# A change to a kernel

A Trainium2 kernel in Tile. Each change is traced through the code before it is run; then its result is given, and at the end why.

## The inputs

From the reference program:

~~~python
D_MODEL = 2048
BATCH = 1
SEQ = 512
DEPTH = 1
MIX_WIDTH = D_MODEL
ATTN_WIDTH = MIX_WIDTH // 2
REC_WIDTH = MIX_WIDTH - ATTN_WIDTH
N_ATTN_HEADS = 8
V_HEAD_DIM = ATTN_WIDTH // N_ATTN_HEADS
QK_NOPE_DIM = 128
QK_ROPE_DIM = 64
QK_HEAD_DIM = QK_NOPE_DIM + QK_ROPE_DIM
Q_LORA_RANK = 512
KV_LORA_RANK = 256
ROPE_THETA = 10000.0
Q_BLOCK = 128
N_REC_HEADS = 8
REC_HEAD_DIM = REC_WIDTH // N_REC_HEADS
CONV_WIDTH = 4
LRU_C = 8.0
N_PEER_HEADS = 8
PEER_TOPK = 16
N_KEYS = 128
N_EXPERTS = N_KEYS * N_KEYS
PEER_QUERY_DIM = 256
PEER_HALF = PEER_QUERY_DIM // 2
TOKEN_CHUNK = 128
EPS = 1e-6
OFF_CQ = 0
OFF_CKV = OFF_CQ + Q_LORA_RANK
OFF_KR = OFF_CKV + KV_LORA_RANK
OFF_XR = OFF_KR + QK_ROPE_DIM
OFF_YG = OFF_XR + REC_WIDTH
IN_COLS = OFF_YG + REC_WIDTH
kernel_name = "hymba_mla_rglru_peer_layer"
~~~

The reference program's inputs, by name, type and shape:

~~~text
x: float32 [1, 512, 2048]
positions: int32 [1, 512]
mix_norm_g: float32 [1, 2048]
w_in: float32 [1, 2048, 2880]
q_norm_g: float32 [1, 512]
w_uq: float32 [1, 512, 1536]
kv_norm_g: float32 [1, 256]
w_ukv: float32 [1, 256, 2048]
q_head_norm_g: float32 [1, 192]
k_head_norm_g: float32 [1, 192]
conv_w: float32 [1, 4, 1024]
conv_b: float32 [1, 1024]
w_rgate: float32 [1, 8, 128, 128]
b_rgate: float32 [1, 1024]
w_igate: float32 [1, 8, 128, 128]
b_igate: float32 [1, 1024]
lru_lambda: float32 [1, 1024]
attn_out_norm_g: float32 [1, 1024]
rec_out_norm_g: float32 [1, 1024]
w_out: float32 [1, 2048, 2048]
ffn_norm_g: float32 [1, 2048]
peer_w_q: float32 [1, 2048, 2048]
peer_keys_1: float32 [1, 8, 128, 128]
peer_keys_2: float32 [1, 8, 128, 128]
peer_u: float32 [1, 16384, 2048]
peer_v: float32 [1, 16384, 2048]
~~~

## The kernel

This version passes the check below. Parts that the changes do not touch are left out, as marked.

~~~python
import math
import numpy as np
import concourse.bass as bass
import concourse.tile as tile
from concourse import mybir
F32 = mybir.dt.float32
F32R = mybir.dt.float32r
BF = mybir.dt.bfloat16
I32 = mybir.dt.int32
U32 = mybir.dt.uint32
AF = mybir.ActivationFunctionType
OP = mybir.AluOpType
AX = mybir.AxisListType
PSUM = bass.MemoryType.PSUM
DRAM = bass.MemoryType.DRAM
S, D = 512, 2048
KT = D // 128
EPS = 1e-6
NTT = S // 128
# ... lines 20 to 25 stand in the diff
K_ID, K_PERM, K_SEL, K_SELR, K_SELK, K_IOTA, K_INVF, K_SGN, K_I16 = 0, 128, 256, 271, 286, 294, 422, 423, 424
NCST = 440
def body(tc, nc, d, dbg=None):
    v, s, g, pe, sy = nc.vector, nc.scalar, nc.gpsimd, nc.tensor, nc.sync
    stop = d.get("stop")
    stk = []
    def pool(name, bufs=1, **kw):
        cm = tc.tile_pool(name=name, bufs=bufs, **kw)
        p = cm.__enter__()
        stk.append((p, cm))
        return p
    def close(p):
        i = [q is p for q, _ in stk].index(True)
# ... lines 39 to 47 stand in the diff
    sy.dma_start(vec, d["vec"])
    ident = cst[:, K_ID:K_ID + 128]
# ... lines 50 to 76 stand in the diff
        pe.matmul(out, al, bh, start=False, stop=stop)
    def rsqrt(out, ssq, n, tmp):
# ... lines 79 to 137 stand in the diff
    krb = krd.tile([64, S], F32, name="krb")
    sy.dma_start(krb, kr[:64])
    lam = vec[:, C_LAM:C_LAM + 8]
    lt = xp.tile([128, 8, 8], F32, name="lt")
    s.activation(lt[:, 0], lam, AF.Abs)
    s.activation(lt[:, 1], lt[:, 0], AF.Exp, scale=-1.0)
    v.tensor_scalar(lt[:, 2], lt[:, 1], 2.0, None, op0=OP.add)
# ... lines 145 to 148 left out
    for n in range(17, 0, -2):
        v.tensor_tensor(lt[:, 4], lt[:, 4], lt[:, 3], op=OP.mult)
        v.tensor_scalar(lt[:, 4], lt[:, 4], 2.0 / n, None, op0=OP.add)
    v.tensor_tensor(lt[:, 4], lt[:, 4], lt[:, 2], op=OP.mult)
    v.tensor_scalar(lt[:, 5], lam, -1.0, 0.0, op0=OP.mult, op1=OP.max)
    v.tensor_tensor(lt[:, 5], lt[:, 5], lt[:, 4], op=OP.add)
    spn = xp.tile([128, 8], F32, name="spn")
# ... lines 156 to 169 stand in the diff
        pgs = []
        for i in range(2):
            h = 2 * hp + i
            ps = proj(6 + h)
            v.tensor_tensor(xpad[:, i, 3:], ps, rb, op=OP.mult)
            v.tensor_scalar(xc[:, i, :], xpad[:, i, 0:S], col(C_CW + h), col(C_CB + h), op0=OP.mult, op1=OP.add)
            for j in range(1, 4):
                v.scalar_tensor_tensor(xc[:, i, :], xpad[:, i, j:j + S], col(C_CW + 8 * j + h), xc[:, i, :],
                                       op0=OP.mult, op1=OP.add)
            pr, pi = bank(), bank()
            pe.matmul(pr, wg[:, 2 * i, :], xc[:, i, :], start=True, stop=True)
            pe.matmul(pi, wg[:, 2 * i + 1, :], xc[:, i, :], start=True, stop=True)
            pgs.append((pr, pi))
            py = proj(14 + h)
            v.tensor_tensor(yg[:, i, :], py, rb, op=OP.mult)
# ... lines 185 to 192 left out
        v.tensor_tensor(gi, gi, xc, op=OP.mult)
        v.tensor_tensor(xc, ga, ga, op=OP.mult)
        for i in range(2):
            v.scalar_tensor_tensor(th[:, i, :], xc[:, i, :], 1.0, th[:, i, :], op0=OP.add, op1=OP.mult)
        s.activation(th, th, AF.Sqrt)
        v.tensor_tensor(gi, gi, th, op=OP.mult)
        s.activation(yg, yg, AF.Gelu)
        for i in range(2):
            h = 2 * hp + i
            v.tensor_tensor_scan(xc[:, i, :], ga[:, i, :], gi[:, i, :], 0.0, op0=OP.mult, op1=OP.add)
            v.tensor_tensor(xc[:, i, :], xc[:, i, :], yg[:, i, :], op=OP.mult)
            s.activation(MBH[:, h, :], xc[:, i, :], AF.Copy, scale=col(C_GB + h))
            v.scalar_tensor_tensor(MBL[:, h, :], xc[:, i, :], col(C_GB + h), MBH[:, h, :].bitcast(F32),
                                   op0=OP.mult, op1=OP.subtract)
            if h == 0:
                s.activation(sqB, xc[:, i, :], AF.Square)
# ... lines 209 to 241 stand in the diff
            pe.matmul(ps[:, t:t + 1], sq[:, t * 128:(t + 1) * 128], ones[:, 0:1], start=True, stop=True)
        r = cp.tile([128, NTT], F32, name=name)
# ... lines 244 to 270 stand in the diff
    pos = ang.bitcast(I32)
    sy.dma_start(pos, d["pos"].to_broadcast([128, S]))
    v.tensor_copy(sinT, pos)
    v.tensor_scalar(sinT, sinT, cst[:, K_INVF:K_INVF + 1], None, op0=OP.mult)
    MAGIC = 12582912.0
    v.tensor_scalar(ang, sinT, 1.0 / (2 * math.pi), MAGIC, op0=OP.mult, op1=OP.add)
    v.tensor_scalar(ang, ang, -MAGIC, None, op0=OP.add)
    c3 = 0.00193500518798828125
    for c in (6.25, 0.03125, c3, 2 * math.pi - 6.28125 - c3):
        v.scalar_tensor_tensor(sinT, ang, -c, sinT, op0=OP.mult, op1=OP.add)
    v.tensor_scalar(sinT, sinT, 3.1415925, -3.1415925, op0=OP.min, op1=OP.max)
    s.activation(cosT, sinT, AF.Abs)
    v.tensor_scalar(cosT, cosT, -1.0, math.pi / 2, op0=OP.mult, op1=OP.add)
    s.activation(cosT, cosT, AF.Sin)
    s.activation(sinT, sinT, AF.Sin)
    v.tensor_scalar(sinT, sinT, cst[:, K_SGN:K_SGN + 1], None, op0=OP.mult)
    perm = cst[:, K_PERM:K_PERM + 128]
    def rope(out, x):
        ps = bank()
        pe.matmul(ps, perm, x, start=True, stop=True)
        v.tensor_tensor(ang, ps, sinT, op=OP.mult)
        v.tensor_tensor(out, x, cosT, op=OP.mult)
        v.tensor_tensor(out, out, ang, op=OP.add)
    kr2 = ap.tile([128, S], F32, name="qrx", bufs=2)
    sy.dma_start(kr2[0:64], krb)
    sy.dma_start(kr2[64:128], krb)
    krsq = ap.tile([128, S], F32, name="krsq")
    s.activation(krsq[:64], kr2[:64], AF.Square)
# ... lines 299 to 340 stand in the diff
                    v.tensor_scalar(t_, ps, col(C_QHN), None, op0=OP.mult)
                    tile_sq(ps, sel(i))
                    qn.append(t_)
                else:
                    t_ = ap.tile([128, S], F32, name="qrx", bufs=2)
                    v.tensor_scalar(t_, ps, col(C_QHR), None, op0=OP.mult)
                    j = 2 * (i - 4)
                    tile_sq(ps, cst[:, K_SELR + 7 - j:K_SELR + 15 - j])
# ... lines 349 to 360 stand in the diff
            kn.append(t_)
        pe.matmul(ssq[:8], cst[:64, K_SELK:K_SELK + 8], krsq[:64], start=False, stop=True)
        rr = ap.tile([128, S], F32, name="rr", bufs=1)
        rr2 = ap.tile([128, S], F32, name="sq", bufs=2)
        rsqrt(rr[:8], ssq[:8], 192, rr2[:8])
        rq = ap.tile([128, NTT, 8], F32, name="rq", bufs=2)
        pq = bank()
# ... lines 368 to 374 stand in the diff
            v.tensor_tensor(kn[i], kn[i], ps, op=OP.mult)
        for j in range(2):
            ps = bank()
            for i in range(2):
                pe.matmul(ps[i * 64:(i + 1) * 64],
                          ident[:8, 4 + 2 * j + i:5 + 2 * j + i].to_broadcast([8, 64]), rr[:8], start=True, stop=True)
# ... lines 381 to 387 stand in the diff
            P = ap.tile([128, 1280], F32, name="P", bufs=2)
            for b in range(NTT):
                n = (b + 1) * 128
                qs = slice(b * 128, (b + 1) * 128)
                ps = bank()
                pe.matmul(ps[:, :n], qn[i][:, qs], kn[i][:, :n], start=True, stop=False)
                pe.matmul(ps[:, :n], qr[i // 2][b0:b0 + 64, qs], krh[i // 2][b0:b0 + 64, :n], start=False, stop=False)
                pe.matmul(ps[:, n - 128:n], identb, maskb, start=False, stop=True)
                sm = ap.tile([128, 4], F32, name="sm", bufs=8)
                v.tensor_reduce(sm[:, 0:1], ps[:, :n], axis=AX.X, op=OP.max)
                v.tensor_scalar(sm[:, 1:2], sm[:, 0:1], rq[:, b, i:i + 1], -1.0, op0=OP.mult, op1=OP.mult)
                Pb = P[:, offs[b]:offs[b] + n]
# ... lines 400 to 405 stand in the diff
                c0 = kb * 128
                for b in range(kb, NTT):
# ... lines 408 to 416 stand in the diff
            else:
                sq = ap.tile([128, S], F32, name="sq", bufs=2)
                s.activation(sq, po, AF.Square)
# ... lines 420 to 426 stand in the diff
            close(stk[-1][0])
        return
    xgp = pool("xg")
# ... lines 430 to 439 stand in the diff
    s2 = fp.tile([128, 4 * NTT], F32, name="s2")
    r2 = fp.tile([128, NTT], F32, name="r2")
    r2t = fp.tile([128, NTT], F32, name="r2t")
    for t in range(NTT):
        for j in range(4):
            jk = bank()
            s.activation(jk, acc[:, t, j * 512:(j + 1) * 512], AF.Square, accum_out=s2[:, 4 * t + j:4 * t + j + 1])
        v.tensor_reduce(r2t[:, t:t + 1], s2[:, 4 * t:4 * t + 4], axis=AX.X, op=OP.add)
# ... lines 448 to 474 stand in the diff
        vals = []
        for hf in range(2):
# ... lines 477 to 487 stand in the diff
            for t in range(NTT):
                ts = slice(t * 128, (t + 1) * 128)
                pe.matmul(sc[:, ts], qT[:, ts], keys[:, m, :], start=True, stop=True)
# ... lines 491 to 497 stand in the diff
                v.match_replace(mr, vv[:, t, 0:8], sc[:, ts], -3e38)
                v.max(vv[:, t, 8:16], mr)
                v.max_index(ix[:, m, 8:16], vv[:, t, 8:16], mr)
            vals.append(vv)
        for t in range(NTT):
            cand = tk.tile([128, 256], F32, name="cand", bufs=2)
# ... lines 504 to 510 stand in the diff
            v.max(tv[:, h, 8:16], cand)
# ... lines 512 to 518 stand in the diff
        for sd in range(2):
            au = tk.tile([128, 128], U32, name="au")
            if sd == 0:
                v.tensor_scalar(au, tp.rearrange("p h k -> p (h k)"), 4, None, op0=OP.logical_shift_right)
            else:
                v.tensor_scalar(au, tp.rearrange("p h k -> p (h k)"), 15, None, op0=OP.bitwise_and)
            af = tk.tile([128, 128], F32, name="af")
            v.tensor_copy(af, au)
            eq = tk.tile([128, 128, 16], BF, name="eq")
            v.tensor_tensor(eq, af[:, :, None].to_broadcast([128, 128, 16]),
                            i16[:, None, :].to_broadcast([128, 128, 16]), op=OP.is_equal)
# ... lines 530 to 532 left out
            e = tk.tile([128, 128], F32, name=f"ef{sd}")
            v.tensor_reduce(e, eq, axis=AX.X, op=OP.add)
            ef.append(e)
        gg = tk.tile([128, 8, 16], F32, name="gg")
        v.tensor_tensor(gg, tv, tv[:, :, 0:1].to_broadcast([128, 8, 16]), op=OP.subtract)
        s.activation(gg, gg, AF.Exp)
        gs = tk.tile([128, 8], F32, name="gs")
        v.tensor_reduce(gs, gg, axis=AX.X, op=OP.add)
        v.reciprocal(gs, gs)
        v.tensor_tensor(gg, gg, gs[:, :, None].to_broadcast([128, 8, 16]), op=OP.mult)
        gf = gg.rearrange("p h k -> p (h k)")
        if t == 0:
            v.scalar_tensor_tensor(E0, ef[0], 128.0, ef[1], op0=OP.mult, op1=OP.add)
# ... lines 546 to 649 stand in the diff
    c = np.ascontiguousarray
    x = a["x"][0]
    o = {"xn": c(x), "xT": c(x.T.reshape(KT, 128, S).transpose(1, 0, 2)), "pos": c(a["positions"])}
    w = a["w_in"][0]
    wm = np.concatenate([w[:, :768], w[:, 832:]], axis=1)
    o["win"] = c(wm.reshape(2, 8, 128, 22, 128).transpose(3, 2, 0, 1, 4)).reshape(22, 128, 2, 1024)
    o["wkr"] = c(w[:, 768:832].reshape(KT, 128, 64).transpose(1, 0, 2)).reshape(128, 1024)
    wuq = a["w_uq"][0].reshape(4, 128, 8, 192)
    tl = []
    for hb in range(2):
        hs = range(4 * hb, 4 * hb + 4)
        m = [wuq[:, :, h, :128] for h in hs]
        m += [np.concatenate([wuq[:, :, 4 * hb + 2 * j, 128:], wuq[:, :, 4 * hb + 2 * j + 1, 128:]], axis=-1)
              for j in range(2)]
        tl.append(np.stack(m))
# ... lines 665 to 718 left out
~~~

## The check

Each version is built for the chip and then run in the instruction-level simulator with its race detector on. The run must end, and the outputs must be finite and agree with the reference within bounds. A version can fail by a data race, a semaphore race, a deadlock, NaN or inf, wrong values, a read of memory that it has not written, or a refusal by the build. The simulator fills memory that was never written with NaN and refuses most reads of bytes that still belong to an earlier tile. Tile gives a tile its slot at its first write; tiles of one tag take their slots in the order in which the code first writes them, while other ready work may be reordered; a deadlock over slots is found when the kernel is built.

## Change 1, to the kernel above

~~~diff
--- before.py
+++ after.py
@@ -20,6 +20,8 @@
 NBLK = 128
 GRP = 4
 TD = S - 128
+PARK = 40
+TPJ = 12
 C_MIX, C_QN, C_KVN, C_QHN, C_QHR, C_KHN, C_KHR = 0, 16, 20, 22, 23, 24, 25
 C_CW, C_CB, C_BR, C_BI, C_LAM, C_GA, C_GB = 26, 58, 66, 74, 82, 90, 98
 NVEC = 106
@@ -39,9 +41,12 @@
         cm = stk.pop(i)[1]
         cm.__exit__(None, None, None)
     cp = pool("const")
-    st = pool("stream")
-    bigp = pool("big")
+    base = pool("base")
     accp = pool("acc")
+    acc = accp.tile([128, NTT, D], F32, name="acc")
+    pp = pool("psum", bufs=8, space=PSUM)
+    def bank():
+        return pp.tile([128, 512], F32, name="ps")
     cst = cp.tile([128, NCST], F32, name="cst")
     sy.dma_start(cst, d["cst"])
     vec = cp.tile([128, NVEC], F32, name="vec")
@@ -50,27 +55,86 @@
     ones = cp.tile([128, 128], F32, name="ones")
     v.memset(ones, 1.0)
     identb = cp.tile([128, 128], BF, name="identb")
-    v.tensor_copy(identb, ident)
     maskb = cp.tile([128, 128], BF, name="maskb")
-    jp = cp.tile([128, 128], F32, name="jp")
-    g.iota(jp, pattern=[[1, 128]], base=0, channel_multiplier=-1, allow_small_or_imprecise_dtypes=True)
-    v.tensor_scalar(maskb, jp, 0.0, -1e30, op0=OP.is_gt, op1=OP.mult)
+    iotab = cp.tile([128, 128], BF, name="iotab")
     def col(c):
         return vec[:, c:c + 1]
-    BIGH = bigp.tile([128, KT, S], F32R, name="BIGH")
-    BIGL = bigp.tile([128, KT, S], F32R, name="BIGL")
-    acc = accp.tile([128, NTT, D], F32, name="acc")
-    def load(src, n=1024):
-        raw = st.tile([128, 1024], F32, name="raw", bufs=3)
-        sy.dma_start(raw[:, :n], src)
-        return raw
-    def split(src, n=1024):
-        raw = load(src, n)
-        hi = st.tile([128, 1024], F32R, name="hi", bufs=2)
-        lo = st.tile([128, 1024], F32R, name="lo", bufs=2)
-        s.activation(hi[:, :n], raw[:, :n], AF.Copy)
-        v.tensor_tensor(lo[:, :n], raw[:, :n], hi[:, :n].bitcast(F32), op=OP.subtract)
+    order = []
+    for m in range(6):
+        order += [("win", m, 0), ("win", m, 1)]
+    order.append(("wkr",))
+    for h in range(8):
+        order += [("win", 6 + h, 0), ("win", 6 + h, 1), ("win", 14 + h, 0), ("win", 14 + h, 1)]
+    for hb in range(2):
+        order += [("wv", hb)] + [("wuq", hb, u) for u in range(3)] + [("wuk", hb)]
+        order += [("wo", dc, 4 + u) for dc in (2 * hb, 2 * hb + 1) for u in range(4)]
+    order += [("wo", dc, u) for dc in range(4) for u in range(4)]
+    order += [("wq", m, 0, u) for m in range(16) for u in range(2)]
+    order = [(k[0], k[1], k[3]) if k[0] == "wq" else k for k in order]
+    JOBS = [("S", b) for b in range(PARK)]
+    for gi in range(PARK // GRP, NBLK // GRP + 1):
+        for i in range(GRP):
+            if gi < NBLK // GRP:
+                JOBS.append(("S", gi * GRP + i))
+            if gi > PARK // GRP:
+                JOBS.append(("V", gi - 1, i))
+    for gi in range(PARK // GRP):
+        for i in range(4):
+            JOBS.append(("V", gi, i))
+    for j in JOBS:
+        if j[0] == "S":
+            order += [("ud", j[1], 0), ("ud", j[1], 1)]
+        else:
+            order += [("vd", j[1], j[2], 0), ("vd", j[1], j[2], 1)]
+    pools = [base]
+    live = {id(base): 0}
+    limit = [0]
+    ready, nxt, used, last = {}, [0], [0], [None]
+    def unit_src(key):
+        if key[0] in ("win", "wq"):
+            return d[key[0]][key[1], :, key[2]]
+        a = d[key[0]]
+        for i in key[1:]:
+            a = a[i]
+        return a
+    def emit_next():
+        ps = pools if nxt[0] < limit[0] else pools[:1]
+        ps = [p for p in ps if live[id(p)] < 2]
+        if nxt[0] >= len(order) or not ps:
+            return False
+        key = order[nxt[0]]
+        nxt[0] += 1
+        p = min(ps, key=lambda p: live[id(p)])
+        live[id(p)] += 1
+        raw = p.tile([128, 1024], F32, name="raw", bufs=2)
+        sy.dma_start(raw, unit_src(key))
+        hi = p.tile([128, 1024], F32R, name="hi", bufs=2)
+        lo = p.tile([128, 1024], F32R, name="lo", bufs=2)
+        s.activation(hi, raw, AF.Copy)
+        v.tensor_tensor(lo, raw, hi.bitcast(F32), op=OP.subtract)
+        ready[key] = (hi, lo, p)
+        return True
+    def need(*key):
+        assert order[used[0]] == key, (order[used[0]], key)
+        if last[0] is not None:
+            live[id(last[0])] -= 1
+        while emit_next():
+            pass
+        used[0] += 1
+        hi, lo, last[0] = ready.pop(key)
         return hi, lo
+    def open_extra(name, until):
+        p = pool(name)
+        pools.append(p)
+        live[id(p)] = 0
+        limit[0] = order.index(until) if until else len(order)
+        return p
+    def close_extra(p):
+        pools.remove(p)
+        assert all(r[2] is not p for r in ready.values())
+        if last[0] is p:
+            last[0] = None
+        close(p)
     def mm3(out, ah, al, bh, bl, start, stop):
         pe.matmul(out, ah, bh, start=start, stop=False)
         pe.matmul(out, ah, bl, start=False, stop=False)
@@ -79,59 +143,65 @@
         v.tensor_scalar(tmp, ssq, 1.0 / n, EPS, op0=OP.mult, op1=OP.add)
         s.activation(tmp, tmp, AF.Sqrt)
         v.reciprocal(out, tmp)
-    pp = pool("psum", bufs=8, space=PSUM)
-    def bank():
-        return pp.tile([128, 512], F32, name="ps")
     MBp = pool("MB")
     MBH = MBp.tile([128, 8, S], F32R, name="MBH")
     MBL = MBp.tile([128, 8, S], F32R, name="MBL")
+    sqB = MBp.tile([128, S], F32, name="sqB")
+    xbig = pool("xbig")
+    XH = xbig.tile([128, KT, S], F32R, name="XH")
+    XL = xbig.tile([128, KT, S], F32R, name="XL")
+    ex = open_extra("ex0", ("wv", 0))
     xp = pool("xp")
+    sl = acc.rearrange("p t (a c) -> p (t a) c", c=512)
+    craw, kr, rb = sl[:, 0:6, :], sl[:, 6, :], sl[:, 7, :]
     for i in range(8):
-        raw = load(d["xT"][:, 2 * i:2 * i + 2, :])
+        raw = xp.tile([128, 1024], F32, name="xs", bufs=2)
+        sy.dma_start(raw, d["xT"][:, 2 * i:2 * i + 2, :])
         for j in range(2):
             k = 2 * i + j
             xs = raw[:, j * 512:(j + 1) * 512]
-            s.activation(BIGH[:, k, :], xs, AF.Copy, scale=col(C_MIX + k))
-            v.scalar_tensor_tensor(BIGL[:, k, :], xs, col(C_MIX + k), BIGH[:, k, :].bitcast(F32),
+            s.activation(XH[:, k, :], xs, AF.Copy, scale=col(C_MIX + k))
+            v.scalar_tensor_tensor(XL[:, k, :], xs, col(C_MIX + k), XH[:, k, :].bitcast(F32),
                                    op0=OP.mult, op1=OP.subtract)
-    ssx = cp.tile([128, 2 * NTT], F32, name="ssx")
+        if i in (0, 1):
+            emit_next()
+    v.tensor_copy(identb, ident)
+    v.tensor_copy(iotab, cst[:, K_IOTA:K_IOTA + 128])
+    jp = xp.tile([128, 128], F32, name="jp")
+    g.iota(jp, pattern=[[1, 128]], base=0, channel_multiplier=-1, allow_small_or_imprecise_dtypes=True)
+    v.tensor_scalar(maskb, jp, 0.0, -1e30, op0=OP.is_gt, op1=OP.mult)
+    def proj(m):
+        ps = bank()
+        for hf in range(2):
+            hi, lo = need("win", m, hf)
+            for k in range(8):
+                kk = hf * 8 + k
+                mm3(ps, hi[:, k * 128:(k + 1) * 128], lo[:, k * 128:(k + 1) * 128], XH[:, kk, :], XL[:, kk, :],
+                    kk == 0, kk == KT - 1)
+        return ps
+    ps0 = proj(0)
+    ssx = xp.tile([128, 2 * NTT], F32, name="ssx")
     for t in range(NTT):
-        sy.dma_start(acc[:, t, :], d["xn"][t * 128:(t + 1) * 128, :])
         for j in range(2):
-            jk = bank()
-            jk2 = bank()
-            s.activation(jk, acc[:, t, j * 1024:j * 1024 + 512], AF.Square, accum_out=ssx[:, 2 * t + j:2 * t + j + 1])
-            sb = xp.tile([128, 1], F32, name="sb", bufs=2)
-            s.activation(jk2, acc[:, t, j * 1024 + 512:j * 1024 + 1024], AF.Square, accum_out=sb)
-            v.tensor_tensor(ssx[:, 2 * t + j:2 * t + j + 1], ssx[:, 2 * t + j:2 * t + j + 1], sb, op=OP.add)
-    rx = cp.tile([128, NTT], F32, name="rx")
-    rt = cp.tile([128, NTT], F32, name="rt")
+            raw = xp.tile([128, 1024], F32, name="xs", bufs=2)
+            sy.dma_start(raw, d["xn"][t * 128:(t + 1) * 128, j * 1024:(j + 1) * 1024])
+            s.activation(raw, raw, AF.Square, accum_out=ssx[:, 2 * t + j:2 * t + j + 1])
+    rx = xp.tile([128, NTT], F32, name="rx")
+    rt = xp.tile([128, NTT], F32, name="rt")
     v.tensor_reduce(rt, ssx.rearrange("p (t j) -> p t j", j=2), axis=AX.X, op=OP.add)
     rsqrt(rx, rt, D, rt)
-    rb = xp.tile([128, S], F32, name="rb")
     pb = bank()
     for t in range(NTT):
         pe.matmul(pb[:, t * 128:(t + 1) * 128], rx[:, t:t + 1].to_broadcast([128, 128]), ident,
                   start=True, stop=True)
     v.tensor_copy(rb, pb)
-    def proj(m):
-        ps = bank()
-        for hf in range(2):
-            hi, lo = split(d["win"][m, :, hf])
-            for k in range(8):
-                kk = hf * 8 + k
-                mm3(ps, hi[:, k * 128:(k + 1) * 128], lo[:, k * 128:(k + 1) * 128], BIGH[:, kk, :], BIGL[:, kk, :],
-                    kk == 0, kk == KT - 1)
-        return ps
-    craw = xp.tile([128, 6, S], F32, name="craw")
     for m in range(6):
-        ps = proj(m)
+        ps = proj(m) if m else ps0
         v.tensor_tensor(craw[:, m, :], ps, rb, op=OP.mult)
-    kr = xp.tile([128, S], F32, name="kr")
     krp = bank()
-    hi, lo = split(d["wkr"])
+    hi, lo = need("wkr")
     for k in range(KT):
-        mm3(krp[:64], hi[:, k * 64:(k + 1) * 64], lo[:, k * 64:(k + 1) * 64], BIGH[:, k, :], BIGL[:, k, :],
+        mm3(krp[:64], hi[:, k * 64:(k + 1) * 64], lo[:, k * 64:(k + 1) * 64], XH[:, k, :], XL[:, k, :],
             k == 0, k == KT - 1)
     v.tensor_tensor(kr[:64], krp[:64], rb[:64], op=OP.mult)
     krd = pool("krd", space=DRAM)
@@ -156,14 +226,10 @@
     spp = xp.tile([128, 8], F32, name="spp")
     v.tensor_scalar(spn, lt[:, 5], -8.0, None, op0=OP.mult)
     v.tensor_scalar(spp, lt[:, 5], 8.0, None, op0=OP.mult)
-    sqB = MBp.tile([128, S], F32, name="sqB")
     for hp in range(4):
         xpad = xp.tile([128, 2, S + 3], F32, name="xpad", bufs=1)
         v.memset(xpad[:, :, 0:3], 0.0)
-        xc = xp.tile([128, 2, S], F32, name="xc", bufs=1)
-        ga = xp.tile([128, 2, S], F32, name="ga", bufs=1)
-        gi = xp.tile([128, 2, S], F32, name="gi", bufs=1)
-        th = xp.tile([128, 2, S], F32, name="th", bufs=1)
+        xc, ga, gi, th = (sl[:, 8 + 2 * i:10 + 2 * i, :] for i in range(4))
         yg = xp.tile([128, 2, S], F32, name="yg", bufs=1)
         wg = xp.tile([128, 4, 128], F32, name="wg", bufs=2)
         sy.dma_start(wg, d["wg"][:, hp])
@@ -209,33 +275,31 @@
             else:
                 s.activation(th[:, i, :], xc[:, i, :], AF.Square)
                 g.tensor_tensor(sqB, sqB, th[:, i, :], op=OP.add)
-    for lo_, n, cb in ((0, 4, C_QN), (4, 2, C_KVN)):
-        ps = bank()
-        for i in range(n):
-            if i % 2 == 0:
-                sq2 = xp.tile([128, 2, S], F32, name="th", bufs=1)
-            sq = sq2[:, i % 2, :]
-            s.activation(sq, craw[:, lo_ + i, :], AF.Square)
-            pe.matmul(ps, ones, sq, start=i == 0, stop=i == n - 1)
-        rcs = xp.tile([128, 2, S], F32, name="yg", bufs=1)
-        rc = rcs[:, 0, :]
-        rsqrt(rc, ps, 128 * n, rcs[:, 1, :])
-        for i in range(n):
-            c = craw[:, lo_ + i, :]
-            v.scalar_tensor_tensor(c, c, col(cb + i), rc, op0=OP.mult, op1=OP.mult)
-            s.activation(BIGH[:, lo_ + i, :], c, AF.Copy)
-            v.tensor_tensor(BIGL[:, lo_ + i, :], c, BIGH[:, lo_ + i, :].bitcast(F32), op=OP.subtract)
-    if dbg == "x":
-        for i in range(14):
-            tmp = xp.tile([128, 2, S], F32, name="th", bufs=1)[:, 0, :]
-            a, b = (BIGH[:, i, :], BIGL[:, i, :]) if i < 6 else (MBH[:, i - 6, :], MBL[:, i - 6, :])
-            v.tensor_tensor(tmp, a.bitcast(F32), b.bitcast(F32), op=OP.add)
-            sy.dma_start(d["dbg"][:, i, :], tmp)
-        while stk:
-            close(stk[-1][0])
-        return
-    close(krd)
+        if hp == 0:
+            for lo_, n, cb in ((0, 4, C_QN), (4, 2, C_KVN)):
+                ps = bank()
+                for i in range(n):
+                    sq = xp.tile([128, S], F32, name="yg2", bufs=2)
+                    s.activation(sq, craw[:, lo_ + i, :], AF.Square)
+                    pe.matmul(ps, ones, sq, start=i == 0, stop=i == n - 1)
+                rc = xp.tile([128, S], F32, name="yg2", bufs=2)
+                rc2 = xp.tile([128, S], F32, name="yg2", bufs=2)
+                rsqrt(rc, ps, 128 * n, rc2)
+                for i in range(n):
+                    c = craw[:, lo_ + i, :]
+                    v.scalar_tensor_tensor(c, c, col(cb + i), rc, op0=OP.mult, op1=OP.mult)
     close(xp)
+    close_extra(ex)
+    close(xbig)
+    cap = pool("cap")
+    CAH = cap.tile([128, 10, S], F32R, name="CAH")
+    CAL = cap.tile([128, 10, S], F32R, name="CAL")
+    for i in range(6):
+        s.activation(CAH[:, i, :], craw[:, i, :], AF.Copy)
+        v.tensor_tensor(CAL[:, i, :], craw[:, i, :], CAH[:, i, :].bitcast(F32), op=OP.subtract)
+    for t in range(NTT):
+        sy.dma_start(acc[:, t, :], d["xn"][t * 128:(t + 1) * 128, :])
+    ap = pool("attn")
     def cols_rsqrt(sq, name):
         ps = bank()
         for t in range(NTT):
@@ -244,27 +308,26 @@
         r2 = cp.tile([128, NTT], F32, name=name + "t")
         rsqrt(r, ps[:, :NTT], 1024, r2)
         return r
-    def out_proj(mh, ml, c0, r):
-        for dc in range(4):
-            pss = [bank() for _ in range(NTT)]
-            for u in range(4):
-                hi, lo = split(d["wo"][dc, c0 // 2 + u])
-                for t in range(NTT):
-                    for c in range(2):
-                        cc = 2 * u + c
-                        ts = slice(t * 128, (t + 1) * 128)
-                        mh_, ml_ = mh[:, cc, ts], ml[:, cc, ts]
-                        wh, wl = hi[:, c * 512:(c + 1) * 512], lo[:, c * 512:(c + 1) * 512]
-                        pe.matmul(pss[t], mh_, wh, start=cc == 0, stop=False)
-                        pe.matmul(pss[t], mh_, wl, start=False, stop=False)
-                        pe.matmul(pss[t], ml_, wh, start=False, stop=cc == 7)
+    OP_PS = {}
+    def out_unit(mh, ml, dc, c0, u, r):
+        if u == 0:
+            OP_PS[0] = [bank() for _ in range(NTT)]
+        pss = OP_PS[0]
+        hi, lo = need("wo", dc, c0 // 2 + u)
+        for t in range(NTT):
+            for c in range(2):
+                cc = 2 * u + c
+                ts = slice(t * 128, (t + 1) * 128)
+                mh_, ml_ = mh(cc)[:, ts], ml(cc)[:, ts]
+                wh, wl = hi[:, c * 512:(c + 1) * 512], lo[:, c * 512:(c + 1) * 512]
+                pe.matmul(pss[t], mh_, wh, start=cc == 0, stop=False)
+                pe.matmul(pss[t], mh_, wl, start=False, stop=False)
+                pe.matmul(pss[t], ml_, wh, start=False, stop=cc == 7)
+        if u == 3:
             for t in range(NTT):
                 a = acc[:, t, dc * 512:(dc + 1) * 512]
                 v.scalar_tensor_tensor(a, pss[t], r[:, t:t + 1], a, op0=OP.mult, op1=OP.add)
     rB = cols_rsqrt(sqB, "rB")
-    out_proj(MBH, MBL, 8, rB)
-    close(MBp)
-    ap = pool("attn")
     cosT = ap.tile([128, S], F32, name="cosT")
     sinT = ap.tile([128, S], F32, name="sinT")
     ang = ap.tile([128, S], F32, name="ang")
@@ -299,42 +362,38 @@
     krot = ap.tile([128, S], F32, name="krot")
     v.tensor_scalar(kr2, kr2, col(C_KHR), None, op0=OP.mult)
     rope(krot, kr2)
-    vn = ap.tile([128, NTT, 1024], F32, name="vn")
-    for nh in range(2):
-        hi, lo = split(d["wv"][nh])
+    sqA = ap.tile([128, S], F32, name="sqA")
+    scale = 192 ** -0.5
+    offs = [0, 128, 384, 768]
+    for hb in range(2):
+        vn = ap.tile([128, NTT, 512], F32, name="vn")
+        hi, lo = need("wv", hb)
         for t in range(NTT):
             ts = slice(t * 128, (t + 1) * 128)
             ps = bank()
             for k in range(2):
                 ks = slice(k * 512, (k + 1) * 512)
-                pe.matmul(ps, BIGH[:, 4 + k, ts], hi[:, ks], start=k == 0, stop=False)
-                pe.matmul(ps, BIGH[:, 4 + k, ts], lo[:, ks], start=False, stop=False)
-                pe.matmul(ps, BIGL[:, 4 + k, ts], hi[:, ks], start=False, stop=k == 1)
-            s.activation(vn[:, t, nh * 512:(nh + 1) * 512], ps, AF.Copy)
-    sqA = ap.tile([128, S], F32, name="sqA")
-    first = [True]
-    scale = 192 ** -0.5
-    for hb in range(2):
+                pe.matmul(ps, CAH[:, 4 + k, ts], hi[:, ks], start=k == 0, stop=False)
+                pe.matmul(ps, CAH[:, 4 + k, ts], lo[:, ks], start=False, stop=False)
+                pe.matmul(ps, CAL[:, 4 + k, ts], hi[:, ks], start=False, stop=k == 1)
+            s.activation(vn[:, t, :], ps, AF.Copy)
         ssq = bank()
         nsq = [0]
-        def add_sq(sq, sel):
-            pe.matmul(ssq[:8], sel, sq, start=nsq[0] == 0, stop=nsq[0] == 10)
+        def tile_sq(src, sl_):
+            sq = ap.tile([128, S], F32, name="sq", bufs=2)
+            s.activation(sq, src, AF.Square)
+            pe.matmul(ssq[:8], sl_, sq, start=nsq[0] == 0, stop=False)
             nsq[0] += 1
         def sel(i):
             return cst[:, K_SEL + 7 - i:K_SEL + 15 - i]
-        def tile_sq(src, sl):
-            sq = ap.tile([128, S], F32, name="sq", bufs=2)
-            s.activation(sq, src, AF.Square)
-            add_sq(sq, sl)
-        qn, qr, kn = [], [], []
+        qn, qr, kn, krh = [], [], [], []
         for u in range(3):
-            n = 1024
-            hi, lo = split(d["wuq"][hb, u])
+            hi, lo = need("wuq", hb, u)
             for m in range(2):
                 ps = bank()
                 for k in range(4):
                     ws = slice((m * 4 + k) * 128, (m * 4 + k + 1) * 128)
-                    mm3(ps, hi[:, ws], lo[:, ws], BIGH[:, k, :], BIGL[:, k, :], k == 0, k == 3)
+                    mm3(ps, hi[:, ws], lo[:, ws], CAH[:, k, :], CAL[:, k, :], k == 0, k == 3)
                 i = 2 * u + m
                 if i < 4:
                     t_ = ap.tile([128, S], F32, name=f"qn{i}")
@@ -349,12 +408,12 @@
                     t2 = ap.tile([128, S], F32, name=f"qr{i - 4}")
                     rope(t2, t_)
                     qr.append(t2)
-        hi, lo = split(d["wuk"][hb])
+        hi, lo = need("wuk", hb)
         for m in range(4):
             ps = bank()
             for k in range(2):
                 ws = slice((m * 2 + k) * 128, (m * 2 + k + 1) * 128)
-                mm3(ps, hi[:, ws], lo[:, ws], BIGH[:, 4 + k, :], BIGL[:, 4 + k, :], k == 0, k == 1)
+                mm3(ps, hi[:, ws], lo[:, ws], CAH[:, 4 + k, :], CAL[:, 4 + k, :], k == 0, k == 1)
             t_ = ap.tile([128, S], F32, name=f"kn{m}")
             v.tensor_scalar(t_, ps, col(C_KHN), None, op0=OP.mult)
             tile_sq(ps, sel(4 + m))
@@ -368,7 +427,6 @@
         for t in range(NTT):
             pe.transpose(pq[:, t * 8:(t + 1) * 8], rr[:8, t * 128:(t + 1) * 128], ident[:8, :8])
         v.tensor_scalar(rq, pq[:, :32].rearrange("p (t h) -> p t h", h=8), scale, None, op0=OP.mult)
-        krh = []
         for i in range(4):
             ps = bank()
             pe.matmul(ps, ident[:8, 4 + i:5 + i].to_broadcast([8, 128]), rr[:8], start=True, stop=True)
@@ -381,7 +439,6 @@
             t_ = ap.tile([128, S], F32, name=f"kr{j}")
             v.tensor_tensor(t_, krot, ps, op=OP.mult)
             krh.append(t_)
-        offs = [0, 128, 384, 768]
         for i in range(4):
             h = 4 * hb + i
             b0 = (i % 2) * 64
@@ -400,6 +457,8 @@
                 s.activation(Pb, ps[:, :n], AF.Exp, bias=sm[:, 1:2], scale=rq[:, b, i:i + 1], accum_out=sm[:, 2:3])
                 v.reciprocal(sm[:, 3:4], sm[:, 2:3])
                 v.tensor_scalar(Pb, Pb, sm[:, 3:4], None, op0=OP.mult)
+            for u in (2 * i, 2 * i + 1):
+                out_unit(lambda c: MBH[:, c, :], lambda c: MBL[:, c, :], 2 * hb + u // 4, 8, u % 4, rB)
             po = bank()
             for kb in range(NTT):
                 pt = bank()
@@ -408,9 +467,10 @@
                     pe.transpose(pt[:, b * 128:(b + 1) * 128], P[:, offs[b] + c0:offs[b] + c0 + 128], ident)
                 PT = ap.tile([128, S], F32, name="PT", bufs=3)
                 s.activation(PT[:, c0:], pt[:, c0:], AF.Copy)
-                pe.matmul(po[:, c0:], vn[:, kb, h * 128:(h + 1) * 128], PT[:, c0:], start=kb == 0, stop=kb == NTT - 1)
-            s.activation(BIGH[:, 8 + h, :], po, AF.Copy, scale=col(C_GA + h))
-            v.scalar_tensor_tensor(BIGL[:, 8 + h, :], po, col(C_GA + h), BIGH[:, 8 + h, :].bitcast(F32),
+                pe.matmul(po[:, c0:], vn[:, kb, i * 128:(i + 1) * 128], PT[:, c0:], start=kb == 0, stop=kb == NTT - 1)
+            m = 6 + h if h < 4 else h - 4
+            s.activation(CAH[:, m, :], po, AF.Copy, scale=col(C_GA + h))
+            v.scalar_tensor_tensor(CAL[:, m, :], po, col(C_GA + h), CAH[:, m, :].bitcast(F32),
                                    op0=OP.mult, op1=OP.subtract)
             if h == 0:
                 s.activation(sqA, po, AF.Square)
@@ -420,7 +480,15 @@
                 g.tensor_tensor(sqA, sqA, sq, op=OP.add)
     rA = cols_rsqrt(sqA, "rA")
     close(ap)
-    out_proj(BIGH[:, 8:16, :], BIGL[:, 8:16, :], 0, rA)
+    close(krd)
+    ex = open_extra("ex1", ("wq", 0, 0))
+    slot = lambda c: 6 + c if c < 4 else c - 4
+    for dc in range(4):
+        for u in range(4):
+            out_unit(lambda c: CAH[:, slot(c), :], lambda c: CAL[:, slot(c), :], dc, 0, u, rA)
+    close_extra(ex)
+    close(cap)
+    close(MBp)
     if dbg == "x2":
         sy.dma_start(d["dbg"].rearrange("(t p) d -> p t d", p=128), acc)
         while stk:
@@ -430,10 +498,16 @@
     xg = xgp.tile([128, D], F32, name="xg")
     W0 = xgp.tile([128, 128], F32, name="W0")
     E0 = xgp.tile([128, 128], I32, name="E0")
-    e1T = xgp.tile([128, TD], F32, name="e1T")
-    e2T = xgp.tile([128, TD], F32, name="e2T")
-    gT = xgp.tile([128, TD], F32, name="gT")
     G0 = xgp.tile([128, 128], F32, name="G0")
+    dots = xgp.tile([128, 128], F32, name="dots")
+    fbig = pool("fbig")
+    XH = fbig.tile([128, NTT, KT, 128], F32R, name="FH")
+    XL = fbig.tile([128, NTT, KT, 128], F32R, name="FL")
+    ex = open_extra("ex2", None)
+    egp = pool("eg")
+    e1T = egp.tile([128, TD], F32, name="e1T")
+    e2T = egp.tile([128, TD], F32, name="e2T")
+    g3T = egp.tile([128, 3, TD], F32, name="g3T")
     fp = pool("ffn")
     grow = fp.tile([128, D], F32, name="grow")
     sy.dma_start(grow, d["fg"].to_broadcast([128, D]))
@@ -448,27 +522,45 @@
         rsqrt(r2[:, t:t + 1], r2t[:, t:t + 1], D, r2t[:, t:t + 1])
         xn = xg if t == 0 else fp.tile([128, D], F32, name="xnat", bufs=2)
         v.scalar_tensor_tensor(xn, acc[:, t, :], r2[:, t:t + 1], grow, op0=OP.mult, op1=OP.mult)
-        ts = slice(t * 128, (t + 1) * 128)
         for kq in range(4):
             ps = bank()
             for k in range(4):
                 kk = 4 * kq + k
                 pe.transpose(ps[:, k * 128:(k + 1) * 128], xn[:, kk * 128:(kk + 1) * 128], ident)
             pv = ps.rearrange("p (k t) -> p k t", k=4)
-            hv, lv = BIGH[:, 4 * kq:4 * kq + 4, ts], BIGL[:, 4 * kq:4 * kq + 4, ts]
+            hv, lv = XH[:, t, 4 * kq:4 * kq + 4, :], XL[:, t, 4 * kq:4 * kq + 4, :]
             s.activation(hv, pv, AF.Copy)
             v.tensor_tensor(lv, pv, hv.bitcast(F32), op=OP.subtract)
     close(fp)
-    Gd = pool("Gd", space=DRAM)
     NCH = TD // 32
-    GD = Gd.tile([NCH, 128, 128, 32], F32, name="GD")
+    dr = pool("dr", space=DRAM)
+    GD = dr.tile([NCH, 128, 128, 32], F32, name="GD")
+    AD = dr.tile([PARK, 128, TD], F32, name="AD")
+    pkp = pool("park")
+    def s_matmuls(b, ps):
+        for hf in range(2):
+            hi, lo = need("ud", b, hf)
+            for k in range(8):
+                kk = hf * 8 + k
+                mm3(ps, hi[:, k * 128:(k + 1) * 128], lo[:, k * 128:(k + 1) * 128],
+                    XH[:, 1:, kk, :], XL[:, 1:, kk, :], kk == 0, kk == KT - 1)
+    parked = [0]
+    def park():
+        b = parked[0]
+        if b >= PARK:
+            return
+        parked[0] += 1
+        ps = bank()
+        s_matmuls(b, ps[:, :TD])
+        a = pkp.tile([128, TD], F32, name="pact", bufs=2)
+        s.activation(a, ps[:, :TD], AF.Gelu)
+        s.dma_start(AD[b], a)
     tk = pool("topk")
     keys = tk.tile([128, 16, 128], F32, name="keys")
     sy.dma_start(keys, d["keys"])
     VI = {}
     for t in range(NTT):
-        VI[t] = (tk.tile([128, 16], F32, name=f"dummy{t}"),
-                 tk.tile([128, 16, 16], U32, name=f"ix{t}"),
+        VI[t] = (tk.tile([128, 16, 16], U32, name=f"ix{t}"),
                  tk.tile([128, 8, 16], F32, name=f"tv{t}"),
                  tk.tile([128, 8, 16], U32, name=f"tp{t}"))
     for h in range(8):
@@ -477,11 +569,11 @@
             m = 2 * h + hf
             ps = bank()
             for uh in range(2):
-                hi, lo = split(d["wq"][m, :, uh])
+                hi, lo = need("wq", m, uh)
                 for k in range(8):
                     kk = uh * 8 + k
-                    mm3(ps, hi[:, k * 128:(k + 1) * 128], lo[:, k * 128:(k + 1) * 128], BIGH[:, kk, :], BIGL[:, kk, :],
-                        kk == 0, kk == KT - 1)
+                    mm3(ps, hi[:, k * 128:(k + 1) * 128], lo[:, k * 128:(k + 1) * 128],
+                        XH[:, :, kk, :], XL[:, :, kk, :], kk == 0, kk == KT - 1)
             qT = tk.tile([128, S], F32, name="qT", bufs=2)
             s.activation(qT, ps, AF.Copy)
             sc = bank()
@@ -491,7 +583,7 @@
             vv = tk.tile([128, NTT, 16], F32, name="vv", bufs=4)
             for t in range(NTT):
                 ts = slice(t * 128, (t + 1) * 128)
-                ix = VI[t][1]
+                ix = VI[t][0]
                 mr = tk.tile([128, 128], F32, name="mr", bufs=2)
                 v.max(vv[:, t, 0:8], sc[:, ts])
                 v.max_index(ix[:, m, 0:8], vv[:, t, 0:8], sc[:, ts])
@@ -504,7 +596,7 @@
             v.tensor_tensor(cand.rearrange("p (a b) -> p a b", b=16),
                             vals[0][:, t, :, None].to_broadcast([128, 16, 16]),
                             vals[1][:, t, None, :].to_broadcast([128, 16, 16]), op=OP.add)
-            tv, tp = VI[t][2], VI[t][3]
+            tv, tp = VI[t][1:]
             v.max(tv[:, h, 0:8], cand)
             v.max_index(tp[:, h, 0:8], tv[:, h, 0:8], cand)
             v.match_replace(cand, tv[:, h, 0:8], cand, -3e38)
@@ -512,7 +604,7 @@
             v.max_index(tp[:, h, 8:16], tv[:, h, 8:16], cand)
     i16 = cst[:, K_I16:K_I16 + 16]
     for t in range(NTT):
-        ix, tv, tp = VI[t][1:]
+        ix, tv, tp = VI[t]
         ixf = tk.tile([128, 8, 2, 16], F32, name="ixf")
         v.tensor_copy(ixf.rearrange("p h s k -> p (h s) k"), ix)
         ef = []
@@ -546,104 +638,182 @@
             v.tensor_copy(G0, gf)
         else:
             ps = bank()
-            for i, (src, dst) in enumerate(((ef[0], e1T), (ef[1], e2T), (gf, gT))):
+            c = slice((t - 1) * 128, t * 128)
+            for i, src in enumerate((ef[0], ef[1], gf)):
                 pe.transpose(ps[:, i * 128:(i + 1) * 128], src, ident)
-                v.tensor_copy(dst[:, (t - 1) * 128:t * 128], ps[:, i * 128:(i + 1) * 128])
-    if dbg == "top":
-        dt_ = tk.tile([128, 2, 128], F32, name="dt_")
-        v.tensor_copy(dt_[:, 0], E0)
-        v.tensor_copy(dt_[:, 1], G0)
-        sy.dma_start(d["dbg"], dt_)
-        while stk:
-            close(stk[-1][0])
-        return
-    iof = cst[:, K_IOTA:K_IOTA + 128]
+            v.tensor_copy(e1T[:, c], ps[:, 0:128])
+            v.tensor_copy(e2T[:, c], ps[:, 128:256])
+            rem = tk.tile([128, 128], F32, name="rem")
+            gb = tk.tile([128, 128], BF, name="gb")
+            v.tensor_copy(rem, ps[:, 256:384])
+            for i in range(3):
+                v.tensor_copy(gb, rem)
+                v.tensor_copy(g3T[:, i, c], gb)
+                if i < 2:
+                    v.tensor_tensor(rem, rem, g3T[:, i, c], op=OP.subtract)
+        park()
+        park()
+    close(tk)
+    gp = pool("gate")
     for c in range(NCH):
-        stg = tk.tile([128, 128, 32], F32, name="stg", bufs=1)
+        stg = gp.tile([128, 128, 32], F32, name="stg", bufs=1)
         for q in range(8):
             ps = bank()
             for i in range(4):
                 tt = c * 32 + q * 4 + i
-                o2 = tk.tile([128, 128], F32, name="o2", bufs=2)
-                o1 = tk.tile([128, 128], F32, name="o1", bufs=2)
-                v.tensor_scalar(o2, iof, e2T[:, tt:tt + 1], None, op0=OP.is_equal)
-                v.tensor_scalar(o1, iof, e1T[:, tt:tt + 1], gT[:, tt:tt + 1], op0=OP.is_equal, op1=OP.mult)
-                pe.matmul(ps[:, i * 128:(i + 1) * 128], o2, o1, start=True, stop=True)
+                o2 = gp.tile([128, 128], BF, name="o2", bufs=4)
+                o1 = gp.tile([128, 3, 128], BF, name="o1", bufs=4)
+                v.tensor_scalar(o2, iotab, e2T[:, tt:tt + 1], None, op0=OP.is_equal)
+                for j in range(3):
+                    v.tensor_scalar(o1[:, j], iotab, e1T[:, tt:tt + 1], g3T[:, j, tt:tt + 1],
+                                    op0=OP.is_equal, op1=OP.mult)
+                for j in range(3):
+                    pe.matmul(ps[:, i * 128:(i + 1) * 128], o2, o1[:, j], start=j == 0, stop=j == 2)
+                if (tt + 1) % TPJ == 0:
+                    park()
             s.activation(stg[:, :, q * 4:(q + 1) * 4].rearrange("p a t -> p t a"),
                          ps.rearrange("p (t a) -> p t a", t=4), AF.Copy)
-        sy.dma_start(GD[c], stg)
-    close(tk)
+        s.dma_start(GD[c], stg)
+    while parked[0] < PARK:
+        park()
+    close(gp)
+    close(pkp)
+    close(egp)
     close(pp)
     ps_s = pool("ps_s", space=PSUM)
     ps_v = pool("ps_v", space=PSUM)
     ep = pool("ep")
-    NG = NBLK // GRP
-    Pt = {}
-    Gt = {}
-    dots = ep.tile([128, 128], F32, name="dots")
-    def gather(tab, j):
-        r = ep.tile([128, D], F32, name="row", bufs=3)
-        g.indirect_dma_start(out=r, out_offset=None, in_=d[tab],
-                             in_offset=bass.IndirectOffsetOnAxis(ap=E0[:, j:j + 1], axis=0))
-        return r
-    def side(i):
-        for j in (2 * i, 2 * i + 1):
-            if j < 128:
-                r = gather("un", j)
-                v.scalar_tensor_tensor(r, r, 1.0, xg, op0=OP.mult, op1=OP.mult, accum_out=dots[:, j:j + 1])
-                if j == 127:
-                    s.activation(W0, dots, AF.Gelu)
-                    v.tensor_tensor(W0, W0, G0, op=OP.mult)
-            else:
-                j -= 128
-                r = gather("vn", j)
-                v.scalar_tensor_tensor(acc[:, 0, :], r, W0[:, j:j + 1], acc[:, 0, :], op0=OP.mult, op1=OP.add)
-    def s_block(b):
+    ctx = tc.manual_schedule()
+    ctx.__enter__()
+    Pt, Gt, At = {}, {}, {}
+    rows = {}
+    NJ = len(JOBS) - PARK
+    ng = [0, 0]
+    def gather():
+        j = ng[0]
+        if j >= 256:
+            return
+        ng[0] += 1
+        r = ep.tile([128, D], F32, name="row", bufs=2)
+        g.indirect_dma_start(out=r, out_offset=None, in_=d["un" if j < 128 else "vn"],
+                             in_offset=bass.IndirectOffsetOnAxis(ap=E0[:, j % 128:j % 128 + 1], axis=0))
+        rows[j] = r
+    def side():
+        j = ng[1]
+        if j >= 256:
+            return
+        ng[1] += 1
+        r = rows.pop(j)
+        if j < 128:
+            v.scalar_tensor_tensor(r, r, 1.0, xg, op0=OP.mult, op1=OP.mult, accum_out=dots[:, j:j + 1])
+            if j == 127:
+                s.activation(W0, dots, AF.Gelu)
+                v.tensor_tensor(W0, W0, G0, op=OP.mult)
+        else:
+            j -= 128
+            v.scalar_tensor_tensor(acc[:, 0, :], r, W0[:, j:j + 1], acc[:, 0, :], op0=OP.mult, op1=OP.add)
+        gather()
+    def gates(gi):
+        G = ep.tile([128, NCH, GRP, 32], F32, name="G", bufs=2)
+        sy.dma_start(G, GD[:, :, gi * GRP:(gi + 1) * GRP, :].rearrange("c p a t -> p c a t"))
+        Gt[gi] = G
+    pcnt = [0]
+    def gated(a, b, mid=None):
         gi, bi = divmod(b, GRP)
-        if bi == 0:
-            G = ep.tile([128, NCH, GRP, 32], F32, name="G", bufs=2)
-            sy.dma_start(G, GD[:, :, b:b + GRP, :].rearrange("c p a t -> p c a t"))
-            Gt[gi] = G
-        ps = ps_s.tile([128, TD], F32, name="pS", bufs=2)
-        for hf in range(2):
-            hi, lo = split(d["ud"][b, hf])
-            for k in range(8):
-                kk = hf * 8 + k
-                mm3(ps, hi[:, k * 128:(k + 1) * 128], lo[:, k * 128:(k + 1) * 128],
-                    BIGH[:, kk, 128:], BIGL[:, kk, 128:], kk == 0, kk == KT - 1)
-        a = ep.tile([128, TD], F32, name="act", bufs=2)
-        s.activation(a, ps, AF.Gelu)
-        v.tensor_tensor(a.rearrange("p (c t) -> p c t", t=32), a.rearrange("p (c t) -> p c t", t=32),
-                        Gt[gi][:, :, bi, :], op=OP.mult)
-        ph = ep.tile([128, TD], F32R, name="ph", bufs=2 * GRP)
-        pl = ep.tile([128, TD], F32R, name="pl", bufs=2 * GRP)
-        s.activation(ph, a, AF.Copy)
-        v.tensor_tensor(pl, a, ph.bitcast(F32), op=OP.subtract)
+        av = a.rearrange("p (c t) -> p c t", t=32)
+        v.tensor_tensor(av, av, Gt[gi][:, :, bi, :], op=OP.mult)
+        q = pcnt[0] % 8
+        pcnt[0] += 1
+        if q < 5:
+            ph, pl = XH[:, 0, 3 * q:3 * q + 3, :], XL[:, 0, 3 * q:3 * q + 3, :]
+        else:
+            ph = ep.tile([128, 3, 128], F32R, name=f"ph{q}")
+            pl = ep.tile([128, 3, 128], F32R, name=f"pl{q}")
+        a3 = a.rearrange("p (c t) -> p c t", t=128)
+        s.activation(ph, a3, AF.Copy)
+        if mid:
+            mid()
+        v.tensor_tensor(pl, a3, ph.bitcast(F32), op=OP.subtract)
         Pt[b] = (ph, pl)
-    def v_group(gi):
-        for dc in range(4):
-            ws = [split(d["vd"][gi, dc, pr]) for pr in range(GRP // 2)]
-            for t in range(3):
-                ts = slice(t * 128, (t + 1) * 128)
-                ps = ps_v.tile([128, 512], F32, name="pV", bufs=6)
-                for bi in range(GRP):
-                    ph, pl = Pt[gi * GRP + bi]
-                    hi, lo = ws[bi // 2]
-                    cs = slice((bi % 2) * 512, (bi % 2 + 1) * 512)
-                    pe.matmul(ps, ph[:, ts], hi[:, cs], start=bi == 0, stop=False)
-                    pe.matmul(ps, ph[:, ts], lo[:, cs], start=False, stop=False)
-                    pe.matmul(ps, pl[:, ts], hi[:, cs], start=False, stop=bi == GRP - 1)
-                a = acc[:, 1 + t, dc * 512:(dc + 1) * 512]
-                v.tensor_tensor(a, ps, a, op=OP.add)
-    for gi in range(NG + 1):
-        if gi < NG:
-            for bi in range(GRP):
-                s_block(gi * GRP + bi)
-                side(gi * GRP + bi)
-        if gi:
-            v_group(gi - 1)
+    debt = [0.0]
+    def pace(x):
+        debt[0] += x
+        while debt[0] >= 1:
+            debt[0] -= 1
+            side()
+    gather()
+    gather()
+    post = []
+    RATE = 256.0 / (2 * NJ - 8)
+    for ji in range(PARK, len(JOBS)):
+        job = JOBS[ji]
+        if job[0] == "S":
+            b = job[1]
+            if b % GRP == 0:
+                if ji == PARK:
+                    gates(b // GRP)
+                if b + GRP < NBLK:
+                    gates(b // GRP + 1)
+            ps = ps_s.tile([128, TD], F32, name="pS", bufs=2)
+            for hf in range(2):
+                hi, lo = need("ud", b, hf)
+                for k in range(8):
+                    kk = hf * 8 + k
+                    mm3(ps, hi[:, k * 128:(k + 1) * 128], lo[:, k * 128:(k + 1) * 128],
+                        XH[:, 1:, kk, :], XL[:, 1:, kk, :], kk == 0, kk == KT - 1)
+                for f in post:
+                    f()
+                post = []
+                pace(RATE)
+            def fin(ps=ps, b=b):
+                a = ep.tile([128, TD], F32, name="act", bufs=2)
+                s.activation(a, ps, AF.Gelu)
+                gated(a, b)
+            post.append(fin)
+        else:
+            _, gi, dc = job
+            tail = gi < PARK // GRP
+            if tail and gi == 0 and dc == 0:
+                def load_parked(gj):
+                    gates(gj)
+                    for b in range(gj * GRP, (gj + 1) * GRP):
+                        a = ep.tile([128, TD], F32, name="act2", bufs=4)
+                        sy.dma_start(a, AD[b])
+                        At[b] = a
+                load_parked(0)
+                for b in range(GRP):
+                    gated(At.pop(b), b)
+            if tail and dc == 0 and gi + 1 < PARK // GRP:
+                load_parked(gi + 1)
+            pss = [ps_v.tile([128, 512], F32, name="pV", bufs=6) for _ in range(3)]
+            for pr in range(2):
+                hi, lo = need("vd", gi, dc, pr)
+                for t in range(3):
+                    for bj in range(2):
+                        ph, pl = Pt[gi * GRP + 2 * pr + bj]
+                        cs = slice(bj * 512, (bj + 1) * 512)
+                        pe.matmul(pss[t], ph[:, t, :], hi[:, cs], start=pr + bj == 0, stop=False)
+                        pe.matmul(pss[t], ph[:, t, :], lo[:, cs], start=False, stop=False)
+                        pe.matmul(pss[t], pl[:, t, :], hi[:, cs], start=False, stop=pr + bj == 2)
+                for f in post:
+                    f()
+                post = []
+                if tail and gi + 1 < PARK // GRP and pr == 1:
+                    b = (gi + 1) * GRP + dc
+                    gated(At.pop(b), b)
+                pace(RATE)
+            def fin(pss=pss, dc=dc):
+                for t in range(3):
+                    a = acc[:, 1 + t, dc * 512:(dc + 1) * 512]
+                    v.tensor_tensor(a, pss[t], a, op=OP.add)
+            post.append(fin)
+    for f in post:
+        f()
+    while ng[1] < 256:
+        side()
     for t in range(NTT):
         sy.dma_start(d["out"][t * 128:(t + 1) * 128, :], acc[:, t, :])
+    ctx.__exit__(None, None, None)
     while stk:
         close(stk[-1][0])
 def layout(a):
~~~

### Trace

1. The diff, hunk by hunk.
 - Constants: PARK=40 and TPJ=12 are added.
 - Setup: pools `stream` and `big` become `base`; `acc` and `psum` open early; `iotab` is added; `split` becomes `order`/`emit_next`/`need`, with extra pools.
 - Input part: XH/XL go in `xbig`; craw, kr, rb, xc, ga, gi, th become slices of `acc`; q/kv normalisation moves under `hp == 0`.
 - Attention: CAH/CAL have 10 rows; `vn` is per half; `out_unit` is interleaved with the heads.
 - FFN: XH/XL become [128,4,16,128]; gates use three bf16 terms; 40 blocks are parked in AD.
 - Last phase: `tc.manual_schedule()`, job list, deferred `post`, tags row, G, act, act2, ph5-7, pS, pV.

2. Do the consumers follow `order`? `need` asserts it. win 0-5, wkr, then 6+h and 14+h match the two `proj` calls. Per half: wv, three wuq, wuk, then `("wo", dc, 4 + u)`, and `c0 // 2 + u` with c0=8 gives 4+u. The wq keys are cut to (wq,m,u), as called. Parks number 4·2 in the t loop plus 384/12=32, so 40. All agree.

3. Can a unit be overwritten early? `need` decrements `live` for the last unit only after its matmuls are in the code, then emits. Each pool holds at most two units and has two slots. `close_extra` finds no unit of its own in `ready`, since `limit` ends at the next phase's first key.

4. SBUF in the input phase, in bytes: const 3616 (later r tiles included), base 24576, acc 32768, MB 34816, xbig 65536, ex0 24576. xp: xs 8192, jp 512, small tiles about 416, xpad 4128, yg 4096, wg 4096, yg2 4096, so 25536. Total 211424 against about 208 KiB usable, as the Trainium skill's SBUF page states. It fits on the printed tiles; lines 145-148 and 185-192 are left out.

5. Attention: 136736 before `attn`. attn: cosT/sinT/ang 6144, qrx 4096, krsq, krot, sqA 6144, vn 8192, sq 4096, qn 8192, qr 4096, kn 8192, rr 2048, rq and sm 512, P 10240, PT 6144, kr 4096, so 72192. The total is 208928, which fits.

6. Last phase: 161312 for const, base, acc, xg, fbig and ex2; ep: row 16384, G 12288, act 3072, act2 6144, ph/pl 9216, so 47104. Total 208416. PSUM is 2+6 banks, exactly 8.

7. Do the `acc` slices collide? Rows 0-5 craw, 6 kr, 7 rb, 8-15 the four pairs: disjoint. The residual DMA comes after `CAH[:, i, :]` has copied craw, and overlaps within the one tile are tracked. `krb` leaves kr by a tracked DMA.

8. CAH rows: h<4 writes 6-9; h≥4 writes 0-3, after the second half's wuq reads. `slot` mirrors this. Rows 4-5 stay.

9. Banks in attention: out_unit holds 4 across two heads, po 1, leaving 3 for transients. The existing ssq bank is likewise held while more than eight others pass, so slots come from the free ones.

10. Gates: each quarter gets a three-matmul group, completed before the next `start=True`. That start clears bits over the bank but not data, as the PSUM page of the Trainium skill says. Finished quarters survive. Three bf16 remainders carry nearly the whole fp32 gate.

11. ph ring: slot q of block b is reused by b+8. The slots in XH[:, 0] cover k 0-14 of token tile 0, last read by wq; `XH[:, 1:]` never touches them. Block 48's `gated` runs in V(11,0), after V(10,3) has read block 40.

12. G has `bufs=2`. First trip, ji=40, b=40: `gates(10)` and `gates(11)` fill both slots. Blocks 41, 42, 43 load none. The reader of G is `gated`, called from `fin`, which is postponed: `post.append(fin)` at the end of a job, run after the first hf matmuls of the next job. So fin(40) runs inside S41, fin(41) in S42, fin(42) in S43, and fin(43) is pending when S43 ends.

13. Which job follows S43? In JOBS the V entries need `gi > PARK // GRP`, so gi=10 has none: S40 S41 S42 S43 S44. S44 opens with `b % GRP == 0` and `b + GRP < NBLK`, hence `gates(12)`. That is a third G tile, while G11 is unread and G10 still has its reader gated(43) ahead in the code.

14. Can the DMA of `gates(12)` simply wait? The block runs inside `tc.manual_schedule()`, taken by its name to hold written order. The DMA sits on the `sy` queue. Next `need("ud", 44, 0)` frees one unit and emits another: `sy.dma_start(raw, ...)` behind gates(12), then `s.activation(hi, raw, AF.Copy)` on ScalarE, then the subtract on VectorE. Only after the matmuls comes fin(43): Gelu on ScalarE, behind that copy, then the multiply reading G10 on VectorE. The chain closes: gates(12) needs G10 released; the release needs gated(43); its Gelu stands behind a copy that needs a raw load queued behind gates(12). The Trainium skill describes the ScalarE and VectorE queues as in-order. Even per-engine order leaves no way out.

15. Is this repeated? At S48, V(10,3) lies between S47 and S48 and flushes fin(47), so `gates(13)` finds G11 already read. A middle trip is clean. At the tail V(30,3) flushes fin(127) before load_parked(0); later loads follow inline `gated` calls. Only b=44 is wrong.

16. Other tags in written order: `side` uses row j before `gather` writes j+2; act2's four tiles are consumed before the next four load; pS of block 42 is read in S43 before S44 writes; pV's earlier three are flushed before the third set. These close.

17. Weighing: addresses, order, arithmetic and space hold on the printed lines. The one fault is the third G tile at b=44, requested before the last read of G10, in a region of fixed order. The forecast is a slot deadlock found when the kernel is built. The doubt is whether manual scheduling still lets the blocked DMA be passed by later work.

Verdict before the run: it deadlocks (chance of passing: 19 in 100).

### Result

The version deadlocked.

~~~text
DeadlockException: Deadlock detected!
Tile G_12805 (needed by I-12806, InstDMACopy from kernel.py::718) is waiting for a slot of tag 'G' (without tag= or offset=, a tile's tag is its name) of pool 'ep' (bufs=2); all of that tag's slots are held by G_12522, G_12524.
Tile row_12844 (needed by I-12847, InstDMACopy from kernel.py::698) is waiting for a slot of tag 'row' (without tag= or offset=, a tile's tag is its name) of pool 'ep' (bufs=2); all of that tag's slots are held by row_12700, row_12771.
If the tiles on a line above must be live at the same time, raise bufs= for their tag or give some of them another tag.
  line 885, in kernel: with tile.TileContext(nc) as tc:
~~~

## Trying a fix

Steps 12 to 14 found this fault. G_12805 is the third G tile, `gates(12)` at b=44; G_12522 and G_12524 are groups 10 and 11. Row_12844 waits behind the stalled VectorE reads of row_12700 and row_12771. The load must follow the flush of `post`.

~~~diff
--- before.py
+++ after.py
@@ -750,9 +750,6 @@
         if job[0] == "S":
             b = job[1]
-            if b % GRP == 0:
-                if ji == PARK:
-                    gates(b // GRP)
-                if b + GRP < NBLK:
-                    gates(b // GRP + 1)
+            if ji == PARK:
+                gates(b // GRP)
             ps = ps_s.tile([128, TD], F32, name="pS", bufs=2)
             for hf in range(2):
@@ -765,4 +762,6 @@
                     f()
                 post = []
+                if hf == 0 and b % GRP == 0 and b + GRP < NBLK:
+                    gates(b // GRP + 1)
                 pace(RATE)
             def fin(ps=ps, b=b):
~~~

At b=44 `gated(43)` now stands before `gates(12)`, so the last read of group 10 precedes the request for its slot. Later trips also load after the flush, and each group arrives before its first `gated`. The two G slots and all space totals stay as they were. The tail was already in order. The remaining risk is a fault that the build stopped short of showing, such as a race or a wrong value. Chance of passing: 83 in 100.

The patched version passed the check.

The run confirms that loading after the flush of `post` closes the deadlock and that no second fault hid behind it; nothing ran on a chip. The patch cures the fault. It gives up issuing each next-group load before the job's first `hf` matmuls. By the code, flushing `post` ahead of `gates` would also put the last read of group 10 first; no run tried it. "stalled VectorE reads of row_12700 and row_12771" is too wide: the read of row_12700 alone stands before that gather.

## Why change 1 failed

A tile beyond `bufs` waits until a slot of its tag is released, as the message states. Where the written order is kept, the last read of an older tile must therefore not depend on work queued behind the first write of the tile that takes its slot, as it did in step 14; that order comes from the code. Before the change, `s_block` multiplied by the gates inline, so each group had been read before a third was requested, and no manual schedule fixed the order.

On a chip. The build stops while the instructions are being ordered, so no program exists and nothing reaches a chip.

The trace in hindsight. Steps 12 to 14 decided it, and they hold. The message also lists a waiting `row` tile, which the trace did not foresee. Step 14 took `tc.manual_schedule()` to keep written order and the `sy` queue to be in-order; both runs fit that, but the message does not state it. For step 15, the patched version left the tail as it was and passed, so the tail needed no repair. The middle trips were moved along with b=44, so no run tested them alone. Step 4's total counts only the printed tiles, and lines are left out; the patched version passed without a complaint about space.

To carry over. When a change defers the last reader of a tile into a later job under a fixed schedule, count for each tag whether the load that needs one slot too many is written before that deferred reader, especially at the first group, where the interleaved jobs are missing.
